# A change to a kernel

A Trainium2 kernel in Tile for eight cores. Each change is traced through the code before it is run; then its result is given, and at the end why.

## The inputs

From the reference program:

~~~python
D_MODEL = 1024
BATCH = 1
SEQ = 512
DEPTH = 1
LRU_WIDTH = D_MODEL // 2
LRU_BLOCKS = 8
LRU_BLOCK = LRU_WIDTH // LRU_BLOCKS
CONV_WIDTH = 4
LRU_C = 8.0
NSA_HEADS = 8
HEAD_DIM = 64
NSA_WIDTH = NSA_HEADS * HEAD_DIM
NSA_KV_HEADS = 2
NSA_GROUP = NSA_HEADS // NSA_KV_HEADS
KV_WIDTH = NSA_KV_HEADS * HEAD_DIM
N_BRANCH = 3
CMP_STRIDE = 16
CMP_BLOCK = 2 * CMP_STRIDE
CMP_HIDDEN = 256
SEL_BLOCK = 64
SEL_TOPK = 16
WINDOW = 512
Q_BLOCK = 128
SEL_Q_CHUNK = 16
MIX_WIDTH = LRU_WIDTH + NSA_WIDTH
IN_SPLITS = (LRU_WIDTH, LRU_WIDTH, NSA_WIDTH, KV_WIDTH, KV_WIDTH, KV_WIDTH, KV_WIDTH, KV_WIDTH, KV_WIDTH, N_BRANCH * NSA_HEADS, NSA_WIDTH)
IN_WIDTH = sum(IN_SPLITS)
ATTN_SCALE = HEAD_DIM ** -0.5
NEG_INF = -1e30
FORCE = 1e6
EPS = 1e-6
kernel_name = 'hymba_rglru_nsa_alibi_adaln_block'
~~~

The reference program's inputs, by name, type and shape, before any split over the cores:

~~~text
x: bfloat16 [1, 512, 1024]
c: bfloat16 [1, 1024]
w_ada: bfloat16 [1, 1024, 3072]
b_ada: bfloat16 [1, 3072]
norm_g: bfloat16 [1, 1024]
w_in: bfloat16 [1, 1024, 2840]
conv_w: bfloat16 [1, 4, 512]
conv_b: bfloat16 [1, 512]
w_rg_a: bfloat16 [1, 8, 64, 64]
b_rg_a: bfloat16 [1, 512]
w_rg_x: bfloat16 [1, 8, 64, 64]
b_rg_x: bfloat16 [1, 512]
lru_lambda: bfloat16 [1, 512]
cmp_pos_k: bfloat16 [1, 32, 64]
cmp_w1_k: bfloat16 [1, 2048, 256]
cmp_w2_k: bfloat16 [1, 256, 64]
cmp_pos_v: bfloat16 [1, 32, 64]
cmp_w1_v: bfloat16 [1, 2048, 256]
cmp_w2_v: bfloat16 [1, 256, 64]
g_q: bfloat16 [1, 64]
g_k_cmp: bfloat16 [1, 64]
g_k_slc: bfloat16 [1, 64]
g_k_win: bfloat16 [1, 64]
g_out_lru: bfloat16 [1, 512]
g_out_nsa: bfloat16 [1, 512]
w_out: bfloat16 [1, 1024, 1024]
~~~

## The kernel

This version passes the check below. Parts that the changes do not touch are left out, as marked.

~~~python
# ... lines 1 to 5 stand in the diff
F32 = mybir.dt.float32
FR = mybir.dt.float32r
OP = mybir.AluOpType
AF = mybir.ActivationFunctionType
# ... lines 10 to 15 stand in the diff
        "b_ada": (None, ALL),
        "conv_w": (None, None, ALL),
        "conv_b": (None, ALL),
        "w_rg_a": (None, ALL, None, None),
        "b_rg_a": (None, ALL),
        "w_rg_x": (None, ALL, None, None),
        "b_rg_x": (None, ALL),
        "lru_lambda": (None, ALL),
        "cmp_w1_k": (None, None, ("core_b", "hbm")),
        "cmp_w1_v": (None, None, ("core_b", "hbm")),
        "g_out_lru": (None, ALL),
        "g_out_nsa": (None, ALL),
    }
def kernel(tc, ins, outs):
    nc = tc.nc
    out = outs[0]
    V, S, G, PE = nc.vector, nc.scalar, nc.gpsimd, nc.tensor
    def act(o, i, f, bias=None, scale=None, accum=None):
        kw = {}
        if bias is not None:
            kw["bias"] = bias
        if scale is not None:
            kw["scale"] = scale
        if accum is not None:
            kw["accum_out"] = accum
        return S.activation(out=o, in_=i, func=f, **kw)
    def ts(o, i, s1, s2, op0, op1=None):
        if op1 is None:
            return V.tensor_scalar(out=o, in0=i, scalar1=s1, scalar2=None, op0=op0)
        return V.tensor_scalar(out=o, in0=i, scalar1=s1, scalar2=s2, op0=op0, op1=op1)
    def tt(o, a, b, op):
        return V.tensor_tensor(out=o, in0=a, in1=b, op=op)
    def stt(o, a, s, b, op0, op1):
        return V.scalar_tensor_tensor(out=o, in0=a, scalar=s, in1=b, op0=op0, op1=op1)
    def mm(o, l, r, start, stop, skip=False):
        if skip:
            return PE.matmul(out=o, lhsT=l, rhs=r, start=start, stop=stop, skip_group_check=True)
        return PE.matmul(out=o, lhsT=l, rhs=r, start=start, stop=stop)
    with (
        tc.sbuf_pool(name="sb", bufs=1) as sb,
        tc.sbuf_pool(name="wk", bufs=3) as wk,
        tc.psum_pool(name="pt", bufs=2) as pt,
        tc.psum_pool(name="pm", bufs=6) as pm,
    ):
        ALLENG = {mybir.EngineType.SP, mybir.EngineType.Pool, mybir.EngineType.PE, mybir.EngineType.Activation, mybir.EngineType.DVE}
# ... lines 61 to 64 left out
        gnr = sb.tile([128, 64], BF, name="gnr")
# ... lines 66 to 70 left out
        w_vz = sb.tile([128, 8, 216], BF, name="w_vz")
# ... lines 72 to 74 left out
        wol = sb.tile([128, 4, 1024], BF, name="wol")
        won = sb.tile([128, 4, 1024], BF, name="won")
        wg = sb.tile([128, 2, 128], BF, name="wg")
        xr = sb.tile([128, 512], BF, name="xr")
# ... lines 79 to 82 left out
        idf = sb.tile([128, 128], F32, name="idf")
        def tpose(o, i, n):
            PE.transpose(o, i, idn[0:n, 0:n])
        def tposef(o, i, n):
            PE.transpose(o, i, idf[0:n, 0:n])
        cau = sb.tile([128, 128], BF, name="cau")
        cmk = sb.tile([128, 4, 31], BF, name="cmk")
        val = sb.tile([128, 4], F32, name="val")
        slp = sb.tile([128, 8], F32, name="slp")
        slc = sb.tile([128, 1], F32, name="slc")
        ones = sb.tile([128, 128], BF, name="ones")
        zer = sb.tile([128, 64], BF, name="zer")
        qkT = sb.tile([65, 3, 512], FR, name="qkT")
        kcT = sb.tile([65, 32], FR, name="kcT")
# ... lines 97 to 99 left out
        epst = sb.tile([128, 1], F32, name="epst")
# ... lines 101 to 105 left out
        modf = mod[:].rearrange("p a b -> p (a b)")
        hT = sb.tile([128, 8, 512], BF, name="hT")
# ... lines 108 to 111 left out
        VN = ["conv_b", "b_rg_a", "b_rg_x", "lru_lambda", "g_q", "g_k_slc", "g_k_win", "g_k_cmp", "g_out_lru"]
        def vload(eng, nm):
            n = 4 + VN.index(nm)
            eng.dma_start(out=vecs[n:n + 1], in_=ins[nm][0].unsqueeze(0).unsqueeze(0).to_broadcast([1, 2, 64]))
        def sumsq(eng, i, lo, hi, o):
            junk = wk.tile([128, 1024], BF, name="junk")
            if eng is S:
                act(junk[:, lo:hi], xt[:, i, lo:hi], AF.Square, accum=o)
            else:
                V.scalar_tensor_tensor(out=junk[:, lo:hi], in0=xt[:, i, lo:hi], scalar=1.0, in1=xt[:, i, lo:hi], op0=OP.mult, op1=OP.mult, accum_out=o)
        def rstd(i, n):
            act(rsx[:, i:i + n], ssx[:, i:i + n], AF.Ln, bias=epst[:], scale=1.0 / 1024)
            act(rsx[:, i:i + n], rsx[:, i:i + n], AF.Exp, scale=-0.5)
        def xdiag(i):
            ts(dgx[:, i, :], idn[:], rsx[:, i:i + 1], None, OP.mult)
# ... lines 127 to 131 left out
        S.preload_act_table_set("natural_log_exp_and_others")
        S.dma_start(out=rows[0:8, :], in_=ins["norm_g"][0].rearrange("(r p) -> r p", p=128))
        S.dma_start(out=rows[8:11, :], in_=ins["b_ada"][0].rearrange("(r p) -> r p", p=128))
# ... lines 135 to 147 left out
        G.memset(idn[:], 0.0)
        G.affine_select(out=idn[:], in_=idn[:], compare_op=OP.not_equal, fill=1.0, base=0, pattern=[[-1, 128]], channel_multiplier=1)
        for h in range(8):
            G.memset(slp[:, h:h + 1], 2.0 ** (-(h + 1)))
        G.memset(epst[:], EPS)
        G.memset(al[0:64, 0:1], 0.0)
        G.iota(al[64:65, :], pattern=[[1, 512]], base=-256, channel_multiplier=0, allow_small_or_imprecise_dtypes=True)
        G.iota(alc[64:65, :], pattern=[[16, 31]], base=31 - 256, channel_multiplier=0, allow_small_or_imprecise_dtypes=True)
        G.dma_start(out=vecs[0:4], in_=ins["conv_w"][0].unsqueeze(1).to_broadcast([4, 2, 64]))
        for nm in VN[:7]:
            vload(G, nm)
        G.memset(wg[:], 0.0)
        ts(c1[:], cT[:], -1.0, 80.0, OP.mult, OP.min)
        act(c1[:], c1[:], AF.Exp)
        ts(c1[:], c1[:], 1.0, None, OP.add)
        V.reciprocal(out=c1[:], in_=c1[:])
        tt(c1[:], c1[:], cT[:], OP.mult)
        V.tensor_copy(out=sc[:, :, 0], in_=c1[:])
        tt(sc[:, :, 1], c1[:], sc[:, :, 0], OP.subtract)
        V.tensor_copy(out=idf[:], in_=idn[:])
        V.tensor_copy(out=slc[:], in_=slp[:, bass.ds(pdv, 1)])
        for b in (0, 1):
            ts(qkT[64:65, b, :], al[64:65, :], slc[64:65, :], None, OP.mult)
        ts(kcT[:, 31:32], al[0:65, 0:1], 0.0, None, OP.mult)
        ts(kcT[64:65, 0:31], alc[64:65, :], slc[64:65, :], None, OP.mult)
        with tc.collective(replica_groups=GROUPS, shared_outs=[mod[:]], sems=1) as cc:
            (rs,) = cc.sems
# ... lines 175 to 178 left out
            pmod = pt.tile([128, 512], F32, name="tp")
            for k in range(8):
                if k == 4:
                    ptr = pt.tile([128, 1024], BF, name="tp")
# ... lines 183 to 188 left out
            n = cc.remote_dma_broadcast_einops(mod[:], modm[:], remote_sem=rs, repeat="R p f -> S p R f")
            cc.wait_inc(rs, n, acquire=[mod[:]])
        px = [pm.tile([128, 512], F32, name="mm") for _ in range(6)] + [pt.tile([128, 512], F32, name="tp") for _ in range(2)]
        sumsq(S, 0, 0, 1024, ssx[:, 0:1])
        sumsq(V, 1, 0, 1024, ssx[:, 1:2])
        V.tensor_copy(out=w_l[0:1, 0, 0, 0:1], in_=ssx[0:1, 1:2])
# ... lines 195 to 223 left out
        G.dma_start(out=posr[0:16, :], in_=ins["cmp_pos_k"][0].rearrange("(a b) d -> a (b d)", b=2))
        G.dma_start(out=posr[16:32, :], in_=ins["cmp_pos_v"][0].rearrange("(a b) d -> a (b d)", b=2))
        G.dma_start(out=gnr[:], in_=ins["g_out_nsa"][0].unsqueeze(0).to_broadcast([128, 64]))
        G.tensor_scalar(out=qkT[64:65, 2, :], in0=al[64:65, :], scalar1=0.0, scalar2=1.0, op0=OP.mult, op1=OP.add)
        G.memset(val[:], 1.0)
        G.affine_select(out=val[:], in_=val[:], compare_op=OP.is_ge, fill=0.0, base=-31, pattern=[[128, 4]], channel_multiplier=1)
        G.memset(cmk[:], 0.0)
        G.affine_select(out=cmk[:], in_=cmk[:], compare_op=OP.is_ge, fill=NEG, base=-31, pattern=[[128, 4], [-16, 31]], channel_multiplier=1)
# ... lines 232 to 242 left out
        col = {nm: vc_[:, 4 + n:5 + n] for n, nm in enumerate(VN)}
        gqk = sb.tile([64, 3], F32, name="gqk")
        sp8 = sb.tile([128, 1], F32, name="sp8")
        spa = sb.tile([128, 2], F32, name="spa")
        def small_vecs():
            ptv = pt.tile([128, 1024], BF, name="tp")
# ... lines 249 to 259 left out
            ptv = pt.tile([128, 1024], BF, name="tp")
            tpose(ptv[:, 0:32], posr[:], 32)
            V.tensor_copy(out=posc[:], in_=ptv[:, 0:32])
        vv = sb.tile([128, 4, 2, 64], BF, name="vv")
        zz = sb.tile([128, 4, 88], F32, name="zz")
        pqs, rqs, qns, sqs = {}, {}, {}, {}
        def qk_mm(i):
            pqs[i] = pq = pm.tile([128, 512], F32, name="mm")
            for k in range(8):
                mm(pq[:, 0:192], hT[:, k, i * 128:(i + 1) * 128], w_qk[:, k, :], k == 0, k == 7)
        def pq3(i):
            return pqs[i][:, 0:192].rearrange("p (a b) -> p a b", b=64)
        def qk_sq(i):
            sqs[i] = sq = sb.tile([128, 3, 64], F32, name=f"sq{i}")
            act(sq[:], pq3(i), AF.Square)
        def qk_red(i):
            rqs[i] = rq = sb.tile([128, 3], F32, name=f"rq{i}")
            V.tensor_reduce(out=rq[:], in_=sqs[i][:], axis=AX.X, op=OP.add)
# ... lines 278 to 281 left out
        def qk_n(i):
            qns[i] = qn = sb.tile([128, 3, 64], F32, name=f"qn{i}")
            tt(qn[:], pq3(i), rqs[i][:].unsqueeze(2).to_broadcast([128, 3, 64]), OP.mult)
        def qk_t(i):
            pqt = pt.tile([128, 512], F32, name="tp")
# ... lines 287 to 292 left out
            pv = pm.tile([128, 512], F32, name="mm")
# ... lines 294 to 297 left out
        keo = sb.tile([128, 2, 256], BF, name="keo")
        pks = [pm.tile([128, 512], F32, name="mm") for _ in range(2)]
        plx = pm.tile([128, 512], F32, name="mm")
# ... lines 301 to 310 left out
        sg = sb.tile([128, 2, 256], F32, name="sg")
        la = sb.tile([128, 256], F32, name="la")
        av = sb.tile([128, 256], F32, name="av")
        om = sb.tile([128, 256], F32, name="om")
        ix = sb.tile([128, 256], F32, name="ix")
        hs = sb.tile([128, 256], F32, name="hs")
        hl = sb.tile([128, 1], F32, name="hl")
        zc = sb.tile([128, 256], F32, name="zc")
        zs = sb.tile([128, 256], F32, name="zs")
        sqh = sb.tile([128, 4, 2, 64], BF, name="sqh")
        ssl = sb.tile([128, 8], F32, name="ssl")
        yl = sb.tile([64, 8, 64], BF, name="yl")
        yla = sb.tile([128, 4, 64], BF, name="yla")
        sla = sb.tile([128, 8], F32, name="sla")
        box = {}
        def conv(j):
            stt(xc[:] if j < 3 else xcb[:], plx[:, j:j + 256], vc_[:, j:j + 1], xc[:], OP.mult, OP.add)
        def lru_gates_mm():
            box["g"] = pg = pm.tile([128, 2, 256], F32, name="mm")
            for t in range(2):
                mm(pg[:, t, :], wg[:, t, :], xcb[:], True, True)
# ... lines 332 to 338 left out
        def lru_z_mm():
            box["z"] = pz = pm.tile([128, 512], F32, name="mm")
# ... lines 341 to 349 left out
        def lru_ss():
            pss = [pm.tile([128, 512], F32, name="mm") for _ in range(2)]
            for hh in range(2):
                hp = hh * 64
                for s in range(4):
                    mm(pss[hh][:, s:s + 1], sqh[hp:hp + 64, s].rearrange("p a b -> p (a b)"), ones[hp:hp + 64, 0:1], True, True, True)
            for hh in range(2):
                V.tensor_copy(out=ssl[:, hh * 4:hh * 4 + 4], in_=pss[hh][:, 0:4])
# ... lines 358 to 361 left out
        hidE = sb.tile([128, 8, 31], BF, name="hidE")
        def mlp_mm():
            pb = pm.tile([128, 512], F32, name="mm")
# ... lines 365 to 367 left out
            ph = pm.tile([128, 512], F32, name="mm")
            for j in range(16):
                for kv, w1 in ((0, w1k), (1, w1v)):
                    mm(ph[kv * 64:kv * 64 + 64, 0:31], w1[:, j, :], keo[:, kv, j:j + 241:8], j == 0, j == 15)
            V.tensor_copy(out=hb[:], in_=pb[:, 0:1])
            ts(z[:], ph[:, 0:31], hb[:], None, OP.add)
        def gelu_a():
            tt(ga[:], z[:], z[:], OP.mult)
            ts(ga[:], ga[:], 0.044715, 1.0, OP.mult, OP.add)
            stt(ga[:], ga[:], -1.5957691216057308, z[:], OP.mult, OP.mult)
            ts(ga[:], ga[:], 80.0, None, OP.min)
            act(ga[:], ga[:], AF.Exp)
        def gelu_b():
            ts(ga[:], ga[:], 1.0, None, OP.add)
            V.reciprocal(out=ga[:], in_=ga[:])
            tt(hid[:], ga[:], z[:], OP.mult)
        sz = sb.tile([128, 4, 88], F32, name="sz")
        gl = sb.tile([128, 4, 3], F32, name="gl")
        zn = sb.tile([128, 4, 64], F32, name="zn")
        def sig3(o, i):
            act(o, i, AF.Exp, scale=-1.0)
            act(o, o, AF.Ln, bias=1.0)
            act(o, o, AF.Exp, scale=-1.0)
        su4 = sb.tile([128, 4, 2], F32, name="su4")
        cf4 = sb.tile([128, 4, 2], F32, name="cf4")
        o4 = sb.tile([128, 4, 64], F32, name="o4")
        yb4 = sb.tile([128, 4, 64], BF, name="yb4")
        ssn4 = sb.tile([128, 4], F32, name="ssn4")
        yn = sb.tile([64, 8, 64], BF, name="yn")
        yna = sb.tile([128, 4, 64], BF, name="yna")
        ssn = sb.tile([128, 8], F32, name="ssn")
        sna = sb.tile([128, 8], F32, name="sna")
        pss_, nms, pes, pts, pTs, pavs = {}, {}, {}, {}, {}, {}
        def a_s(i, b):
            nk = (i + 1) * 128
            pss_[i, b] = ps = pm.tile([128, 512], F32, name="mm")
            mm(ps[:, 0:nk], qkT[:, 2, i * 128:(i + 1) * 128], qkT[:, b, 0:nk], True, False, True)
            mm(ps[:, nk - 128:nk], idn[:], cau[:], False, True, True)
        def a_max(i, b):
            nk = (i + 1) * 128
            nms[i, b] = nm = sb.tile([128, 1], F32, name=f"nm{i}{b}")
            V.tensor_reduce(out=nm[:], in_=pss_[i, b][:, 0:nk], axis=AX.X, op=OP.max, negate=True)
        def a_exp(i, b):
            nk = (i + 1) * 128
            pes[i, b] = pe = sb.tile([128, 512], BF, name=f"pe{i}{b}")
            act(pe[:, 0:nk], pss_[i, b][:, 0:nk], AF.Exp, bias=nms[i, b][:], accum=su4[:, i, b:b + 1])
        def a_t(i, b):
            pts[i, b] = ptt = pt.tile([128, 1024], BF, name="tp")
            for j in range(i + 1):
                tpose(ptt[:, j * 128:(j + 1) * 128], pes[i, b][:, j * 128:(j + 1) * 128], 128)
        def a_cp(i, b, eng):
            nk = (i + 1) * 128
            pTs[i, b] = pT = sb.tile([128, 512], BF, name=f"pT{i}{b}")
            if eng is V:
                V.tensor_copy(out=pT[:, 0:nk], in_=pts[i, b][:, 0:nk])
            else:
                act(pT[:, 0:nk], pts[i, b][:, 0:nk], AF.Copy)
        def a_cf(i):
            V.reciprocal(out=cf4[:, i], in_=su4[:, i])
            tt(cf4[:, i], cf4[:, i], gl[:, i, 1:3], OP.mult)
        def a_av(i, b):
            if b == 0:
                pavs[i] = pm.tile([128, 512], F32, name="mm")
            for j in range(i + 1):
                mm(pavs[i][:, b * 64:(b + 1) * 64], pTs[i, b][:, j * 128:(j + 1) * 128], vv[:, j, b, :], b == 0 and j == 0, j == i, True)
        def a_o(i, first=None):
            if first is None:
                act(o4[:, i], pavs[i][:, 0:64], AF.Copy, scale=cf4[:, i, 0:1])
            else:
                stt(o4[:, i], pavs[i][:, 0:64], cf4[:, i, 0:1], first, OP.mult, OP.add)
            stt(o4[:, i], pavs[i][:, 64:128], cf4[:, i, 1:2], o4[:, i], OP.mult, OP.add)
        def a_sq(i):
            osq = sb.tile([128, 64], F32, name=f"osq{i}")
            act(osq[:], o4[:, i], AF.Square, accum=ssn4[:, i:i + 1])
        def a_y(i, n):
            tt(yb4[:, i:i + n], o4[:, i:i + n], zn[:, i:i + n], OP.mult)
        def a_yt(i, n, eng):
            pyt = pt.tile([128, 1024], BF, name="tp")
            for j in range(n):
                tpose(pyt[0:64, j * 128:(j + 1) * 128], yb4[:, i + j], 128)
            dst = yn[:, 2 * i:2 * i + 2 * n, :].rearrange("p a b -> p (a b)")
            if eng is V:
                V.tensor_copy(out=dst, in_=pyt[0:64, 0:128 * n])
            else:
                act(dst, pyt[0:64, 0:128 * n], AF.Copy)
        hsel = sb.tile([128, 4, 31], BF, name="hsel")
        vcm = sb.tile([31, 64], BF, name="vcm")
        ksq = sb.tile([31, 64], F32, name="ksq")
        kss = sb.tile([31, 1], F32, name="kss")
        kcn = sb.tile([31, 64], F32, name="kcn")
        cm = sb.tile([128, 4], F32, name="cm")
        ce = sb.tile([128, 4, 31], F32, name="ce")
        cp = sb.tile([128, 4, 31], BF, name="cp")
        cpT = sb.tile([31, 512], BF, name="cpT")
        oc = sb.tile([128, 4, 64], F32, name="oc")
        def c_kv():
            V.tensor_copy(out=hsel[:], in_=hidE[:, bass.ds((pdv // 4) * 4, 4), :])
            box["k"] = pkc = pm.tile([128, 512], F32, name="mm")
            for q in range(4):
                mm(pkc[0:31, 0:64], hsel[0:64, q, :], w2[0:64, q, :], q == 0, q == 3)
            box["v"] = pvc = pm.tile([128, 512], F32, name="mm")
            for q in range(4):
                mm(pvc[0:31, 0:64], hsel[64:128, q, :], w2[64:128, q, :], q == 0, q == 3)
            act(ksq[:], pkc[0:31, 0:64], AF.Square, accum=kss[:])
            act(kss[:], kss[:], AF.Ln, bias=epst[0:31], scale=1.0 / 64)
            act(kss[:], kss[:], AF.Exp, scale=-0.5)
        def c_kn():
            V.tensor_copy(out=vcm[:], in_=box["v"][0:31, 0:64])
            ts(kcn[:], box["k"][0:31, 0:64], kss[:], None, OP.mult)
        def c_kt():
            pct = pt.tile([128, 512], F32, name="tp")
            tposef(pct[0:64, 0:31], kcn[:], 31)
            ts(kcT[0:64, 0:31], pct[0:64, 0:31], gqk[:, 2:3], None, OP.mult)
        def c_s():
            psc = pm.tile([128, 512], F32, name="mm")
            box["s"] = pscv = psc[:, 0:128].rearrange("p (a b) -> p a b", a=4)
            for i in range(4):
                mm(pscv[:, i, :], qkT[:, 2, i * 128:(i + 1) * 128], kcT[:], True, False, True)
                mm(pscv[:, i, 0:31], idn[:], cmk[:, i, :], False, True, True)
        def c_max():
            V.tensor_reduce(out=cm[:], in_=box["s"][:, :, 0:31], axis=AX.X, op=OP.max)
            tt(ce[:], box["s"][:, :, 0:31], cm[:].unsqueeze(2).to_broadcast([128, 4, 31]), OP.subtract)
            act(cp[:], ce[:], AF.Exp)
        def c_t():
            box["t"] = pcp = pt.tile([128, 1024], BF, name="tp")
            for i in range(4):
                tpose(pcp[0:31, i * 128:(i + 1) * 128], cp[:, i, :], 128)
        def c_sum():
            V.tensor_reduce(out=cm[:], in_=cp[:], axis=AX.X, op=OP.add)
            V.reciprocal(out=cm[:], in_=cm[:])
            tt(cm[:], cm[:], val[:], OP.mult)
            tt(cm[:], cm[:], gl[:, :, 0], OP.mult)
        def c_cp():
            act(cpT[:], box["t"][0:31, 0:512], AF.Copy)
        def c_av():
            box["c"] = pcv = pm.tile([128, 512], F32, name="mm")
            for i in range(4):
                mm(pcv[:, i * 64:(i + 1) * 64], cpT[:, i * 128:(i + 1) * 128], vcm[:], i == 0, True, True)
        def c_oc():
            tt(oc[:], box["c"][:, 0:256].rearrange("p (a b) -> p a b", a=4), cm[:].unsqueeze(2).to_broadcast([128, 4, 64]), OP.mult)
        gb = sb.tile([128, 512], F32, name="gb")
        rl = sb.tile([128, 1], F32, name="rl")
# ... lines 510 to 517 stand in the diff
            for k in range(8):
                hp = (k // 4) * 64
                mm(pgb[hp:hp + 64, (k % 4) * 128:(k % 4) * 128 + 128], ones[:, 0:64], dgg[:, k, :], True, True, True)
            act(gb[:], pgb[:], AF.Copy)
        def rowrms(o, src):
            V.tensor_reduce(out=o, in_=src, axis=AX.X, op=OP.add)
            act(o, o, AF.Ln, bias=epst[:], scale=1.0 / 512)
            act(o, o, AF.Exp, scale=-0.5)
        def outproj(y, w):
            p = pm.tile([128, 512], F32, name="mm")
            for r in range(4):
                for hh in range(2):
                    mm(p[hh * 64:hh * 64 + 64, :], y[:, r, :], w[:, r, hh * 512:(hh + 1) * 512], r == 0, r == 3)
            return p
        box2 = {}
        def opencoll(outs_, k):
            box2["cm"] = cmgr = tc.collective(replica_groups=GROUPS, shared_outs=outs_, sems=k)
            box2["cc"] = cmgr.__enter__()
        def uncoll():
            box2["cm"].__exit__(None, None, None)
        for k in range(3):
            cmp_mm(k)
        mm(plx[0:64, 0:3], zer[:, 0:64], zer[:, 0:3], True, False, True)
        for k in range(3):
            lx_mm(k)
        for k in range(3, 8):
            cmp_mm(k)
            lx_mm(k)
        nc.sync.dma_start(out=w2[0:64], in_=ins["cmp_w2_k"][0].rearrange("(q p) c -> p q c", p=64))
        nc.sync.dma_start(out=w2[64:128], in_=ins["cmp_w2_v"][0].rearrange("(q p) c -> p q c", p=64))
        for hh in range(2):
            nc.sync.dma_start(out=xr[hh * 64:hh * 64 + 64, :], in_=ins["x"][0, bass.ds(psp * 64, 64), hh * 512:(hh + 1) * 512])
# ... lines 550 to 640 stand in the diff
        act(av[:], la[:], AF.Exp)
# ... lines 642 to 651 stand in the diff
        n = cc.remote_dma_broadcast_einops(hidE[:], hid[:], remote_sem=cc.sems[0], repeat="R p f -> S p R f")
# ... lines 653 to 832 stand in the diff
        a_y(0, 2)
        a_sq(0)
        a_sq(1)
        pyt01 = pt.tile([128, 1024], BF, name="tp")
        for j in range(2):
            tpose(pyt01[0:64, j * 128:(j + 1) * 128], yb4[:, 0 + j], 128)
        act(yn[:, 0:4, :].rearrange("p a b -> p (a b)"), pyt01[0:64, 0:256], AF.Copy)
        pss = pm.tile([128, 512], F32, name="mm")
        for h in range(2):
            mm(pss[:, h * 4:h * 4 + 4], sel[:, h].rearrange("p a b -> p (a b)"), ssn4[:], h == 0, True, True)
        V.tensor_copy(out=ssn[:].rearrange("p (i h) -> p h i", h=2), in_=pss[:, 0:8].rearrange("p (h i) -> p h i", h=2))
        cc = box2["cc"]
        n1 = cc.remote_dma_broadcast_einops(yna[:], yn[:], remote_sem=cc.sems[0], rearrange="R (p q) S f -> S (R p) q f", sizes={"q": 4})
        n2 = cc.remote_dma_broadcast_einops(sna[:].unsqueeze(2), ssn[:].unsqueeze(2), remote_sem=cc.sems[1], rearrange="R p S f -> S p R f")
# ... lines 847 to 861 stand in the diff
~~~

## The check

Each version is built for the chip and then run in the instruction-level simulator with its race detector on. The run must end, and the outputs must be finite and agree with the reference within bounds. A version can fail by a data race, a semaphore race, a deadlock, NaN or inf, wrong values, a read of memory that it has not written, or a refusal by the build. The simulator fills memory that was never written with NaN and refuses most reads of bytes that still belong to an earlier tile. Tile gives a tile its slot at its first write; tiles of one tag take their slots in the order in which the code first writes them, while other ready work may be reordered; a deadlock over slots is found when the kernel is built.

## Change 1, to the kernel above

~~~diff
--- before.py
+++ after.py
@@ -1,5 +1,6 @@
 from concourse import mybir
 import concourse.bass as bass
+from concourse.libnrt import PhysicalAddress, get_dma_mask_from_physical, logical_to_physical_core_id
 GROUPS = [list(range(8))]
 ALL = ("core_a", "core_b", "hbm")
 BF = mybir.dt.bfloat16
@@ -10,6 +11,9 @@
 AX = mybir.AxisListType
 NEG = -1e30
 EPS = 1e-6
+NQ = 1
+QW = 512 // NQ
+NE = 2
 def input_shard_spec():
     return {
         "w_ada": (None, None, ALL),
@@ -510,8 +514,8 @@
         rn = sb.tile([128, 1], F32, name="rn")
         base = sb.tile([128, 512], F32, name="base")
         f1 = sb.tile([128, 512], F32, name="f1")
-        res = sb.tile([128, 512], BF, name="res")
-        rall = sb.tile([128, 8, 512], BF, name="rall")
+        ress = [sb.tile([128, QW], BF, name=f"res{q}") for q in range(NQ)]
+        ralls = [sb.tile([128, 8, QW], BF, name=f"rall{q}") for q in range(NQ)]
         dgg = sb.tile([128, 8, 128], BF, name="dgg")
         def gate_rows():
             pgb = pm.tile([128, 512], F32, name="mm")
@@ -550,91 +554,91 @@
         nc.sync.dma_start(out=wol[:], in_=ins["w_out"][0, 0:512, :].rearrange("(p q) c -> p q c", q=4))
         ptv = pt.tile([128, 1024], BF, name="tp")
         tpose(ptv[:, 0:13], vecs[0:13].rearrange("a b c -> a (b c)"), 13)
+        act(keo[:, 1, :], pks[1][:, 0:256], AF.Copy)
+        opencoll([hidE[:]], 1)
+        qk_mm(2)
         act(keo[:, 0, :], pks[0][:, 0:256], AF.Copy)
-        opencoll([hidE[:]], 1)
-        qk_mm(0)
-        act(keo[:, 1, :], pks[1][:, 0:256], AF.Copy)
         V.tensor_copy(out=vc_[:, 0:13], in_=ptv[:, 0:13])
         stt(spa[:, 1:2], col["lru_lambda"], -1.0, col["lru_lambda"], OP.mult, OP.max)
         ts(spa[:, 0:1], col["lru_lambda"], -1.0, 0.0, OP.mult, OP.max)
         act(xc[:], plx[:, 0:256], AF.Identity, bias=col["conv_b"], scale=vc_[:, 0:1])
         ts(gqk[:], vc_[0:64, 9:12], col["g_q"][0:64], 0.125, OP.mult, OP.mult)
         qk_mm(1)
-        G.tensor_scalar(out=dgg[:, 2, :], in0=idf[:], scalar1=modf[:, 18:19], scalar2=None, op0=OP.mult)
+        G.tensor_scalar(out=dgg[:, 6, :], in0=idf[:], scalar1=modf[:, 22:23], scalar2=None, op0=OP.mult)
         act(spa[:, 1:2], spa[:, 1:2], AF.Exp, scale=-1.0)
         act(spa[:, 1:2], spa[:, 1:2], AF.Ln, bias=1.0)
         conv(1)
-        qk_sq(0)
-        G.tensor_scalar(out=dgg[:, 1, :], in0=idf[:], scalar1=modf[:, 17:18], scalar2=None, op0=OP.mult)
+        qk_sq(2)
+        G.tensor_scalar(out=dgg[:, 5, :], in0=idf[:], scalar1=modf[:, 21:22], scalar2=None, op0=OP.mult)
         ptp = pt.tile([128, 1024], BF, name="tp")
         tpose(ptp[:, 0:32], posr[:], 32)
         conv(2)
-        qk_mm(3)
+        qk_mm(0)
         qk_sq(1)
         V.tensor_copy(out=posc[:], in_=ptp[:, 0:32])
+        G.tensor_scalar(out=dgg[:, 7, :], in0=idf[:], scalar1=modf[:, 23:24], scalar2=None, op0=OP.mult)
+        conv(3)
+        qk_mm(3)
+        tt(sp8[:], spa[:, 0:1], spa[:, 1:2], OP.add)
+        qk_red(1)
+        G.tensor_scalar(out=dgg[:, 2, :], in0=idf[:], scalar1=modf[:, 18:19], scalar2=None, op0=OP.mult)
+        qk_sq(0)
+        ts(sp8[:], sp8[:], -8.0, None, OP.mult)
+        qk_red(2)
+        act(rqs[1][:], rqs[1][:], AF.Ln, bias=epst[:], scale=1.0 / 64)
+        lru_gates_mm()
+        G.tensor_scalar(out=dgg[:, 1, :], in0=idf[:], scalar1=modf[:, 17:18], scalar2=None, op0=OP.mult)
+        qk_red(0)
+        act(rqs[1][:], rqs[1][:], AF.Exp, scale=-0.5)
+        qk_sq(3)
+        pv2 = pm.tile([128, 512], F32, name="mm")
+        for k in range(8):
+            mm(pv2[:, 0:216], hT[:, k, 256:384], w_vz[:, k, :], k == 0, k == 7)
+        ts(sg[:, 0, :], box["g"][:, 0, :], col["b_rg_a"], -40.0, OP.add, OP.max)
+        act(rqs[0][:], rqs[0][:], AF.Ln, bias=epst[:], scale=1.0 / 64)
         G.tensor_scalar(out=dgg[:, 4, :], in0=idf[:], scalar1=modf[:, 20:21], scalar2=None, op0=OP.mult)
-        conv(3)
-        qk_mm(2)
-        tt(sp8[:], spa[:, 0:1], spa[:, 1:2], OP.add)
-        qk_red(0)
-        G.tensor_scalar(out=dgg[:, 5, :], in0=idf[:], scalar1=modf[:, 21:22], scalar2=None, op0=OP.mult)
-        qk_sq(3)
-        ts(sp8[:], sp8[:], -8.0, None, OP.mult)
-        qk_red(1)
-        act(rqs[0][:], rqs[0][:], AF.Ln, bias=epst[:], scale=1.0 / 64)
-        lru_gates_mm()
-        G.tensor_scalar(out=dgg[:, 3, :], in0=idf[:], scalar1=modf[:, 19:20], scalar2=None, op0=OP.mult)
+        act(rqs[2][:], rqs[2][:], AF.Ln, bias=epst[:], scale=1.0 / 64)
+        ts(sg[:, 1, :], box["g"][:, 1, :], col["b_rg_x"], -40.0, OP.add, OP.max)
+        act(rqs[0][:], rqs[0][:], AF.Exp, scale=-0.5)
+        act(rqs[2][:], rqs[2][:], AF.Exp, scale=-0.5)
+        G.tensor_scalar(out=dgg[:, 0, :], in0=idf[:], scalar1=modf[:, 16:17], scalar2=None, op0=OP.mult)
         qk_red(3)
-        act(rqs[0][:], rqs[0][:], AF.Exp, scale=-0.5)
-        qk_sq(2)
-        pv0 = pm.tile([128, 512], F32, name="mm")
-        for k in range(8):
-            mm(pv0[:, 0:216], hT[:, k, 0:128], w_vz[:, k, :], k == 0, k == 7)
-        act(rqs[1][:], rqs[1][:], AF.Ln, bias=epst[:], scale=1.0 / 64)
-        ts(sg[:, 0, :], box["g"][:, 0, :], col["b_rg_a"], -40.0, OP.add, OP.max)
-        G.tensor_scalar(out=dgg[:, 0, :], in0=idf[:], scalar1=modf[:, 16:17], scalar2=None, op0=OP.mult)
-        act(rqs[3][:], rqs[3][:], AF.Ln, bias=epst[:], scale=1.0 / 64)
-        ts(sg[:, 1, :], box["g"][:, 1, :], col["b_rg_x"], -40.0, OP.add, OP.max)
-        act(rqs[3][:], rqs[3][:], AF.Exp, scale=-0.5)
-        act(rqs[1][:], rqs[1][:], AF.Exp, scale=-0.5)
-        G.tensor_scalar(out=dgg[:, 7, :], in0=idf[:], scalar1=modf[:, 23:24], scalar2=None, op0=OP.mult)
-        qk_red(2)
         pb = pm.tile([128, 512], F32, name="mm")
         for j in range(16):
             mm(pb[0:64, 0:1], w1k[:, j, :], posc[:, j:j + 1], j == 0, j == 15)
             mm(pb[64:128, 0:1], w1v[:, j, :], posc[:, 16 + j:17 + j], j == 0, j == 15)
         act(sg[:], sg[:], AF.Exp, scale=-1.0)
-        qk_n(3)
-        G.tensor_scalar(out=dgg[:, 6, :], in0=idf[:], scalar1=modf[:, 22:23], scalar2=None, op0=OP.mult)
+        qk_n(1)
+        G.tensor_scalar(out=dgg[:, 3, :], in0=idf[:], scalar1=modf[:, 19:20], scalar2=None, op0=OP.mult)
         qk_n(0)
         ph = pm.tile([128, 512], F32, name="mm")
         for j in range(16):
             for kv, w1 in ((0, w1k), (1, w1v)):
                 mm(ph[kv * 64:kv * 64 + 64, 0:31], w1[:, j, :], keo[:, kv, j:j + 241:8], j == 0, j == 15)
         act(sg[:], sg[:], AF.Ln, bias=1.0)
-        qk_n(1)
+        qk_n(2)
         V.tensor_copy(out=hb[:], in_=pb[:, 0:1])
-        ts(zz[:, 0, :], pv0[:, 128:216], -40.0, None, OP.max)
+        ts(zz[:, 2, :], pv2[:, 128:216], -40.0, None, OP.max)
         lru_z_mm()
         act(sg[:], sg[:], AF.Exp, scale=-1.0)
         ts(z[:], ph[:, 0:31], hb[:], None, OP.add)
         tt(ga[:], z[:], z[:], OP.mult)
         ts(ga[:], ga[:], 0.044715, 1.0, OP.mult, OP.add)
-        act(rqs[2][:], rqs[2][:], AF.Ln, bias=epst[:], scale=1.0 / 64)
+        act(rqs[3][:], rqs[3][:], AF.Ln, bias=epst[:], scale=1.0 / 64)
         stt(ga[:], ga[:], -1.5957691216057308, z[:], OP.mult, OP.mult)
         G.tensor_tensor(out=ix[:], in0=sg[:, 1, :], in1=xcb[:], op=OP.mult)
         ts(ga[:], ga[:], 80.0, None, OP.min)
-        act(rqs[2][:], rqs[2][:], AF.Exp, scale=-0.5)
+        act(rqs[3][:], rqs[3][:], AF.Exp, scale=-0.5)
         ts(la[:], sg[:, 0, :], sp8[:], -1e-7, OP.mult, OP.min)
-        pqt0 = pt.tile([128, 512], F32, name="tp")
+        pqt2 = pt.tile([128, 512], F32, name="tp")
         for b in (2, 0, 1):
-            tposef(pqt0[0:64, b * 128:(b + 1) * 128], qns[0][:, b, :], 128)
-        act(vv[:, 0], pv0[:, 0:128].rearrange("p (a b) -> p a b", b=64), AF.Copy)
+            tposef(pqt2[0:64, b * 128:(b + 1) * 128], qns[2][:, b, :], 128)
+        act(vv[:, 2], pv2[:, 0:128].rearrange("p (a b) -> p a b", b=64), AF.Copy)
         act(ga[:], ga[:], AF.Exp)
         lru_z_ts()
-        pqt3 = pt.tile([128, 512], F32, name="tp")
+        pqt1 = pt.tile([128, 512], F32, name="tp")
         for b in (2, 0, 1):
-            tposef(pqt3[0:64, b * 128:(b + 1) * 128], qns[3][:, b, :], 128)
+            tposef(pqt1[0:64, b * 128:(b + 1) * 128], qns[1][:, b, :], 128)
         act(om[:], la[:], AF.Exp, scale=2.0)
         ts(ga[:], ga[:], 1.0, None, OP.add)
         V.reciprocal(out=ga[:], in_=ga[:])
@@ -642,10 +646,10 @@
         pv3 = pm.tile([128, 512], F32, name="mm")
         for k in range(8):
             mm(pv3[:, 0:216], hT[:, k, 384:512], w_vz[:, k, :], k == 0, k == 7)
-        qk_n(2)
+        qk_n(3)
         act(om[:], om[:], AF.Ln, bias=1.0, scale=-1.0)
         tt(hid[:], ga[:], z[:], OP.mult)
-        tt(qkT[0:64, 0:2, 384:512], pqt3[0:64, 0:256].rearrange("p (a b) -> p a b", a=2),
+        tt(qkT[0:64, 0:2, 128:256], pqt1[0:64, 0:256].rearrange("p (a b) -> p a b", a=2),
            gqk[:, 0:2].unsqueeze(2).to_broadcast([64, 2, 128]), OP.mult)
         act(zs[:], zc[:], AF.Exp, scale=-1.0)
         cc = box2["cc"]
@@ -653,180 +657,180 @@
         cc.wait_inc(cc.sems[0], n, acquire=[hidE[:]])
         uncoll()
         act(om[:], om[:], AF.Exp, scale=0.5)
-        tt(qkT[0:64, 0:2, 0:128], pqt0[0:64, 0:256].rearrange("p (a b) -> p a b", a=2),
+        tt(qkT[0:64, 0:2, 256:384], pqt2[0:64, 0:256].rearrange("p (a b) -> p a b", a=2),
            gqk[:, 0:2].unsqueeze(2).to_broadcast([64, 2, 128]), OP.mult)
         opencoll([yla[:], sla[:]], 2)
-        pv2 = pm.tile([128, 512], F32, name="mm")
+        pv0 = pm.tile([128, 512], F32, name="mm")
         for k in range(8):
-            mm(pv2[:, 0:216], hT[:, k, 256:384], w_vz[:, k, :], k == 0, k == 7)
+            mm(pv0[:, 0:216], hT[:, k, 0:128], w_vz[:, k, :], k == 0, k == 7)
         act(zs[:], zs[:], AF.Ln, bias=1.0)
         ts(zz[:, 3, :], pv3[:, 128:216], -40.0, None, OP.max)
+        act(qkT[0:64, 2, 256:384], pqt2[0:64, 256:384], AF.Copy)
+        act(zs[:], zs[:], AF.Exp, scale=-1.0)
+        pqt3 = pt.tile([128, 512], F32, name="tp")
+        for b in (2, 0, 1):
+            tposef(pqt3[0:64, b * 128:(b + 1) * 128], qns[3][:, b, :], 128)
+        G.tensor_tensor(out=ix[:], in0=ix[:], in1=om[:], op=OP.mult)
+        act(qkT[0:64, 2, 128:256], pqt1[0:64, 256:384], AF.Copy)
+        ts(zz[:, 0, :], pv0[:, 128:216], -40.0, None, OP.max)
+        act(vv[:, 0], pv0[:, 0:128].rearrange("p (a b) -> p a b", b=64), AF.Copy)
+        stt(zc[:], zc[:], col["g_out_lru"], zs[:], OP.mult, OP.mult)
+        pqt0 = pt.tile([128, 512], F32, name="tp")
+        for b in (2, 0, 1):
+            tposef(pqt0[0:64, b * 128:(b + 1) * 128], qns[0][:, b, :], 128)
+        act(vv[:, 3], pv3[:, 0:128].rearrange("p (a b) -> p a b", b=64), AF.Copy)
         act(qkT[0:64, 2, 384:512], pqt3[0:64, 256:384], AF.Copy)
-        act(zs[:], zs[:], AF.Exp, scale=-1.0)
-        pqt2 = pt.tile([128, 512], F32, name="tp")
-        for b in (2, 0, 1):
-            tposef(pqt2[0:64, b * 128:(b + 1) * 128], qns[2][:, b, :], 128)
-        G.tensor_tensor(out=ix[:], in0=ix[:], in1=om[:], op=OP.mult)
-        act(qkT[0:64, 2, 0:128], pqt0[0:64, 256:384], AF.Copy)
-        ts(zz[:, 2, :], pv2[:, 128:216], -40.0, None, OP.max)
-        act(vv[:, 2], pv2[:, 0:128].rearrange("p (a b) -> p a b", b=64), AF.Copy)
-        stt(zc[:], zc[:], col["g_out_lru"], zs[:], OP.mult, OP.mult)
-        pqt1 = pt.tile([128, 512], F32, name="tp")
-        for b in (2, 0, 1):
-            tposef(pqt1[0:64, b * 128:(b + 1) * 128], qns[1][:, b, :], 128)
-        act(vv[:, 3], pv3[:, 0:128].rearrange("p (a b) -> p a b", b=64), AF.Copy)
-        act(qkT[0:64, 2, 256:384], pqt2[0:64, 256:384], AF.Copy)
-        tt(qkT[0:64, 0:2, 256:384], pqt2[0:64, 0:256].rearrange("p (a b) -> p a b", a=2),
+        tt(qkT[0:64, 0:2, 384:512], pqt3[0:64, 0:256].rearrange("p (a b) -> p a b", a=2),
            gqk[:, 0:2].unsqueeze(2).to_broadcast([64, 2, 128]), OP.mult)
         pv1 = pm.tile([128, 512], F32, name="mm")
         for k in range(8):
             mm(pv1[:, 0:216], hT[:, k, 128:256], w_vz[:, k, :], k == 0, k == 7)
-        act(qkT[0:64, 2, 128:256], pqt1[0:64, 256:384], AF.Copy)
+        act(qkT[0:64, 2, 0:128], pqt0[0:64, 256:384], AF.Copy)
         V.tensor_tensor_scan(out=hs[0:64], data0=av[0:64], data1=ix[0:64], initial=0.0, op0=OP.mult, op1=OP.add)
         V.tensor_copy(out=hsel[:], in_=hidE[:, bass.ds((pdv // 4) * 4, 4), :])
-        a_s(0, 1)
+        pgb = pm.tile([128, 512], F32, name="mm")
+        for k in range(8):
+            hp = (k // 4) * 64
+            mm(pgb[hp:hp + 64, (k % 4) * 128:(k % 4) * 128 + 128], ones[:, 0:64], dgg[:, k, :], True, True, True)
         V.tensor_copy(out=hl[64:128], in_=hs[0:64, 255:256])
         V.tensor_tensor_scan(out=hs[64:128], data0=av[64:128], data1=ix[64:128], initial=hl[64:128], op0=OP.mult, op1=OP.add)
         act(vv[:, 1], pv1[:, 0:128].rearrange("p (a b) -> p a b", b=64), AF.Copy)
         pkc = pm.tile([128, 512], F32, name="mm")
         for q in range(4):
             mm(pkc[0:31, 0:64], hsel[0:64, q, :], w2[0:64, q, :], q == 0, q == 3)
-        a_s(0, 0)
-        act(ksq[:], pkc[0:31, 0:64], AF.Square, accum=kss[:])
+        tt(qkT[0:64, 0:2, 0:128], pqt0[0:64, 0:256].rearrange("p (a b) -> p a b", a=2),
+           gqk[:, 0:2].unsqueeze(2).to_broadcast([64, 2, 128]), OP.mult)
         pvc = pm.tile([128, 512], F32, name="mm")
         for q in range(4):
             mm(pvc[0:31, 0:64], hsel[64:128, q, :], w2[64:128, q, :], q == 0, q == 3)
-        tt(qkT[0:64, 0:2, 128:256], pqt1[0:64, 0:256].rearrange("p (a b) -> p a b", a=2),
-           gqk[:, 0:2].unsqueeze(2).to_broadcast([64, 2, 128]), OP.mult)
-        pgb = pm.tile([128, 512], F32, name="mm")
-        for k in range(8):
-            hp = (k // 4) * 64
-            mm(pgb[hp:hp + 64, (k % 4) * 128:(k % 4) * 128 + 128], ones[:, 0:64], dgg[:, k, :], True, True, True)
-        act(kss[:], kss[:], AF.Ln, bias=epst[0:31], scale=1.0 / 64)
+        act(sqh[:], hs[:].rearrange("p (a b) -> p a b", a=4).unsqueeze(2).to_broadcast([128, 4, 2, 64]), AF.Square)
         G.tensor_tensor(out=yl[:, 4:8, :].rearrange("p a b -> p (a b)"), in0=hs[64:128, :], in1=zc[64:128, :], op=OP.mult)
-        act(sqh[:], hs[:].rearrange("p (a b) -> p a b", a=4).unsqueeze(2).to_broadcast([128, 4, 2, 64]), AF.Square)
         V.tensor_tensor(out=yl[:, 0:4, :].rearrange("p a b -> p (a b)"), in0=hs[0:64, :], in1=zc[0:64, :], op=OP.mult)
+        a_s(3, 1)
         ts(zz[:, 1, :], pv1[:, 128:216], -40.0, None, OP.max)
-        act(kss[:], kss[:], AF.Exp, scale=-0.5)
-        a_max(0, 1)
-        a_s(3, 1)
-        a_max(0, 0)
-        act(sz[:], zz[:], AF.Exp, scale=-1.0)
-        ts(kcn[:], pkc[0:31, 0:64], kss[:], None, OP.mult)
+        act(ksq[:], pkc[0:31, 0:64], AF.Square, accum=kss[:])
         V.tensor_copy(out=vcm[:], in_=pvc[0:31, 0:64])
-        a_exp(0, 1)
+        act(gb[:], pgb[:], AF.Copy)
         V.tensor_copy(out=won[0:1, 0, 0:1], in_=hsel[0:1, 0, 0:1])
         nc.sync.dma_start(out=won[:], in_=ins["w_out"][0, 512:1024, :].rearrange("(p q) c -> p q c", q=4))
-        pct = pt.tile([128, 512], F32, name="tp")
-        tposef(pct[0:64, 0:31], kcn[:], 31)
+        a_s(3, 0)
         a_max(3, 1)
-        a_s(3, 0)
-        a_exp(0, 0)
-        act(sz[:], sz[:], AF.Ln, bias=1.0)
+        act(kss[:], kss[:], AF.Ln, bias=epst[0:31], scale=1.0 / 64)
+        act(sz[:], zz[:], AF.Exp, scale=-1.0)
+        pssl1 = pm.tile([128, 512], F32, name="mm")
+        for s in range(4):
+            mm(pssl1[:, s:s + 1], sqh[64:128, s].rearrange("p a b -> p (a b)"), ones[64:128, 0:1], True, True, True)
         pssl0 = pm.tile([128, 512], F32, name="mm")
         for s in range(4):
             mm(pssl0[:, s:s + 1], sqh[0:64, s].rearrange("p a b -> p (a b)"), ones[0:64, 0:1], True, True, True)
-        ts(kcT[0:64, 0:31], pct[0:64, 0:31], gqk[:, 2:3], None, OP.mult)
-        pssl1 = pm.tile([128, 512], F32, name="mm")
-        for s in range(4):
-            mm(pssl1[:, s:s + 1], sqh[64:128, s].rearrange("p a b -> p (a b)"), ones[64:128, 0:1], True, True, True)
         a_max(3, 0)
+        act(kss[:], kss[:], AF.Exp, scale=-0.5)
+        a_s(2, 1)
         a_exp(3, 1)
-        c_s()
+        ts(kcn[:], pkc[0:31, 0:64], kss[:], None, OP.mult)
+        V.tensor_copy(out=ssl[:, 0:4], in_=pssl0[:, 0:4])
         V.tensor_copy(out=ssl[:, 4:8], in_=pssl1[:, 0:4])
-        V.tensor_copy(out=ssl[:, 0:4], in_=pssl0[:, 0:4])
-        act(sz[:], sz[:], AF.Exp, scale=-1.0)
-        V.reciprocal(out=cf4[:, 0], in_=su4[:, 0])
+        a_exp(3, 0)
+        a_s(2, 0)
+        a_max(2, 1)
         cc = box2["cc"]
         n1 = cc.remote_dma_broadcast_einops(yla[:], yl[:], remote_sem=cc.sems[0], rearrange="R (p q) S f -> S (R p) q f", sizes={"q": 4})
         n2 = cc.remote_dma_broadcast_einops(sla[:].unsqueeze(2), ssl[:].unsqueeze(2), remote_sem=cc.sems[1], rearrange="R p S f -> S p R f")
         cc.wait_inc(cc.sems[0], n1, acquire=[yla[:]])
         cc.wait_inc(cc.sems[1], n2, acquire=[sla[:]])
         uncoll()
-        a_s(2, 1)
-        a_exp(3, 0)
-        V.tensor_reduce(out=cm[:], in_=box["s"][:, :, 0:31], axis=AX.X, op=OP.max)
-        G.tensor_tensor(out=zn[:], in0=zz[:, :, 0:64], in1=sz[:, :, 0:64], op=OP.mult)
-        a_s(2, 0)
-        tt(ce[:], box["s"][:, :, 0:31], cm[:].unsqueeze(2).to_broadcast([128, 4, 31]), OP.subtract)
-        a_max(2, 1)
-        act(gb[:], pgb[:], AF.Copy)
+        pct = pt.tile([128, 512], F32, name="tp")
+        tposef(pct[0:64, 0:31], kcn[:], 31)
         a_s(1, 1)
-        G.tensor_tensor(out=zn[:], in0=zn[:], in1=gnr[:].unsqueeze(1).to_broadcast([128, 4, 64]), op=OP.mult)
+        opencoll([yna[:], sna[:]], 2)
         a_max(2, 0)
+        act(sz[:], sz[:], AF.Ln, bias=1.0)
         a_s(1, 0)
         a_exp(2, 1)
+        ts(kcT[0:64, 0:31], pct[0:64, 0:31], gqk[:, 2:3], None, OP.mult)
+        a_s(0, 1)
+        a_max(1, 1)
+        a_s(0, 0)
+        a_exp(2, 0)
+        a_max(1, 0)
         a_t(3, 1)
-        a_max(1, 1)
-        opencoll([yna[:], sna[:]], 2)
+        a_max(0, 1)
+        c_s()
+        a_max(0, 0)
+        a_exp(1, 1)
+        V.reciprocal(out=cf4[:, 3], in_=su4[:, 3])
+        V.reciprocal(out=cf4[:, 2], in_=su4[:, 2])
+        a_exp(1, 0)
+        a_t(3, 0)
+        V.tensor_reduce(out=cm[:], in_=box["s"][:, :, 0:31], axis=AX.X, op=OP.max)
+        a_exp(0, 1)
+        tt(ce[:], box["s"][:, :, 0:31], cm[:].unsqueeze(2).to_broadcast([128, 4, 31]), OP.subtract)
+        pl = outproj(yla, wol)
+        a_exp(0, 0)
+        a_cp(3, 0, V)
         act(cp[:], ce[:], AF.Exp)
-        a_t(3, 0)
-        a_max(1, 0)
-        a_exp(2, 0)
+        V.reciprocal(out=cf4[:, 1], in_=su4[:, 1])
+        a_cp(3, 1, S)
+        V.reciprocal(out=cf4[:, 0], in_=su4[:, 0])
+        V.tensor_reduce(out=rl[:], in_=sla[:], axis=AX.X, op=OP.add)
         V.tensor_reduce(out=cm[:], in_=cp[:], axis=AX.X, op=OP.add)
+        V.reciprocal(out=cm[:], in_=cm[:])
+        act(sz[:], sz[:], AF.Exp, scale=-1.0)
+        tt(cm[:], cm[:], val[:], OP.mult)
+        act(rl[:], rl[:], AF.Ln, bias=epst[:], scale=1.0 / 512)
         V.tensor_copy(out=gl[:], in_=sz[:, :, 64:88].rearrange("p i (a b) -> p i a b", b=8)[:, :, :, bass.ds(pdv, 1)].rearrange("p i a o -> p i (a o)"))
-        a_cp(3, 0, V)
-        a_exp(1, 1)
-        V.reciprocal(out=cm[:], in_=cm[:])
+        G.tensor_tensor(out=zn[:], in0=zz[:, :, 0:64], in1=sz[:, :, 0:64], op=OP.mult)
+        act(rl[:], rl[:], AF.Exp, scale=-0.5)
+        c_t()
+        tt(cf4[:, 1], cf4[:, 1], gl[:, 1, 1:3], OP.mult)
         tt(cf4[:, 0], cf4[:, 0], gl[:, 0, 1:3], OP.mult)
-        c_t()
-        tt(cm[:], cm[:], val[:], OP.mult)
-        a_exp(1, 0)
-        V.reciprocal(out=cf4[:, 3], in_=su4[:, 3])
         tt(cm[:], cm[:], gl[:, :, 0], OP.mult)
-        V.reciprocal(out=cf4[:, 2], in_=su4[:, 2])
+        tt(cf4[:, 2], cf4[:, 2], gl[:, 2, 1:3], OP.mult)
         tt(cf4[:, 3], cf4[:, 3], gl[:, 3, 1:3], OP.mult)
-        tt(cf4[:, 2], cf4[:, 2], gl[:, 2, 1:3], OP.mult)
-        pl = outproj(yla, wol)
-        V.tensor_reduce(out=rl[:], in_=sla[:], axis=AX.X, op=OP.add)
+        stt(base[:], pl[:], rl[:], gb[:], OP.mult, OP.mult)
+        a_t(2, 1)
         c_cp()
-        V.reciprocal(out=cf4[:, 1], in_=su4[:, 1])
-        tt(cf4[:, 1], cf4[:, 1], gl[:, 1, 1:3], OP.mult)
-        a_cp(3, 1, S)
-        act(rl[:], rl[:], AF.Ln, bias=epst[:], scale=1.0 / 512)
-        act(rl[:], rl[:], AF.Exp, scale=-0.5)
-        a_t(2, 1)
-        stt(base[:], pl[:], rl[:], gb[:], OP.mult, OP.mult)
-        a_t(1, 1)
-        c_av()
-        a_cp(2, 1, S)
+        G.tensor_tensor(out=zn[:], in0=zn[:], in1=gnr[:].unsqueeze(1).to_broadcast([128, 4, 64]), op=OP.mult)
         a_av(3, 0)
         a_av(3, 1)
+        tt(base[:], base[:], xr[:], OP.add)
+        a_cp(2, 1, S)
+        a_t(1, 1)
+        a_t(2, 0)
         a_cp(1, 1, S)
-        tt(base[:], base[:], xr[:], OP.add)
-        a_t(2, 0)
+        c_av()
+        a_cp(2, 0, V)
+        a_t(1, 0)
         c_oc()
-        a_t(1, 0)
-        stt(o4[:, 3], pavs[3][:, 0:64], cf4[:, 3, 0:1], oc[:, 3], OP.mult, OP.add)
-        a_cp(2, 0, V)
-        a_cp(1, 0, V)
         a_t(0, 1)
-        stt(o4[:, 3], pavs[3][:, 64:128], cf4[:, 3, 1:2], o4[:, 3], OP.mult, OP.add)
         a_av(2, 0)
         a_av(2, 1)
+        a_cp(1, 0, V)
         a_cp(0, 1, S)
-        a_y(3, 1)
-        a_sq(3)
+        stt(o4[:, 3], pavs[3][:, 0:64], cf4[:, 3, 0:1], oc[:, 3], OP.mult, OP.add)
         a_t(0, 0)
+        stt(o4[:, 3], pavs[3][:, 64:128], cf4[:, 3, 1:2], o4[:, 3], OP.mult, OP.add)
         a_av(1, 0)
         a_av(1, 1)
         stt(o4[:, 2], pavs[2][:, 0:64], cf4[:, 2, 0:1], oc[:, 2], OP.mult, OP.add)
         a_cp(0, 0, V)
-        pyt3 = pt.tile([128, 1024], BF, name="tp")
-        for j in range(1):
-            tpose(pyt3[0:64, j * 128:(j + 1) * 128], yb4[:, 3 + j], 128)
+        a_sq(3)
         stt(o4[:, 2], pavs[2][:, 64:128], cf4[:, 2, 1:2], o4[:, 2], OP.mult, OP.add)
         act(o4[:, 1], pavs[1][:, 0:64], AF.Copy, scale=cf4[:, 1, 0:1])
         a_av(0, 0)
         a_av(0, 1)
+        a_y(3, 1)
         a_y(2, 1)
         a_sq(2)
-        V.tensor_copy(out=yn[:, 6:8, :].rearrange("p a b -> p (a b)"), in_=pyt3[0:64, 0:128])
+        pyt3 = pt.tile([128, 1024], BF, name="tp")
+        for j in range(1):
+            tpose(pyt3[0:64, j * 128:(j + 1) * 128], yb4[:, 3 + j], 128)
+        stt(o4[:, 1], pavs[1][:, 64:128], cf4[:, 1, 1:2], o4[:, 1], OP.mult, OP.add)
+        act(o4[:, 0], pavs[0][:, 0:64], AF.Copy, scale=cf4[:, 0, 0:1])
         pyt2 = pt.tile([128, 1024], BF, name="tp")
         for j in range(1):
             tpose(pyt2[0:64, j * 128:(j + 1) * 128], yb4[:, 2 + j], 128)
-        stt(o4[:, 1], pavs[1][:, 64:128], cf4[:, 1, 1:2], o4[:, 1], OP.mult, OP.add)
-        act(o4[:, 0], pavs[0][:, 0:64], AF.Copy, scale=cf4[:, 0, 0:1])
+        V.tensor_copy(out=yn[:, 6:8, :].rearrange("p a b -> p (a b)"), in_=pyt3[0:64, 0:128])
         act(yn[:, 4:6, :].rearrange("p a b -> p (a b)"), pyt2[0:64, 0:128], AF.Copy)
         stt(o4[:, 0], pavs[0][:, 64:128], cf4[:, 0, 1:2], o4[:, 0], OP.mult, OP.add)
         tt(o4[:, 0:2], o4[:, 0:2], oc[:, 0:2], OP.add)
@@ -847,15 +851,27 @@
         cc.wait_inc(cc.sems[0], n1, acquire=[yna[:]])
         cc.wait_inc(cc.sems[1], n2, acquire=[sna[:]])
         uncoll()
-        with tc.collective(replica_groups=GROUPS, shared_outs=[rall[:]], sems=1) as cc:
-            (rs,) = cc.sems
+        with tc.collective(replica_groups=GROUPS, shared_outs=[t[:] for t in ralls], sems=NQ) as cc:
             pn = outproj(yna, won)
             rowrms(rn[:], sna[:])
-            stt(f1[:], pn[:], rn[:], gb[:], OP.mult, OP.mult)
-            tt(res[:], f1[:], base[:], OP.add)
-            n = cc.remote_dma_broadcast_einops(rall[:], res[:], remote_sem=rs, repeat="R p f -> S p R f")
-            cc.wait_inc(rs, n, acquire=[rall[:]])
-        ov = out[0].rearrange("(r t) (h n) -> h t r n", t=64, h=2)
-        nc.sync.dma_start(out=ov[0], in_=rall[0:64])
-        S.dma_start(out=ov[1], in_=rall[64:128])
+            for q in range(NQ):
+                cs = slice(q * QW, (q + 1) * QW)
+                stt(f1[:, cs], pn[:, cs], rn[:], gb[:, cs], OP.mult, OP.mult)
+                tt(ress[q][:], f1[:, cs], base[:, cs], OP.add)
+            for arm in tc.SwitchCoreId([mybir.EngineType.Pool]):
+                me = arm.logical % 8
+                root = logical_to_physical_core_id(arm.logical % 128 - me, arm.node_id_4, trn_type="TRN2")
+                pa = PhysicalAddress.from_phys(root)
+                mask = get_dma_mask_from_physical(arm.pa.phys, root)
+                eng = [e for e in range(16) if mask >> e & 1]
+                use = sum(1 << e for e in eng[:NE])
+                for q in range(NQ):
+                    cc.remote_dma(ralls[q][:, me, :], ress[q][:], remote_sem=cc.sems[q], pid=pa.pnc, routing_id=pa.rid, dma_engine_mask=use)
+                if me == 0:
+                    for q in range(NQ):
+                        cc.wait_inc(cc.sems[q], 8 * NE, acquire=[ralls[q][:]])
+        ov = out[0].rearrange("(r t) (h q n) -> q h t r n", t=64, h=2, q=NQ)
+        for q in range(NQ):
+            nc.sync.dma_start(out=ov[q, 0], in_=ralls[q][0:64])
+            S.dma_start(out=ov[q, 1], in_=ralls[q][64:128])
         manual.__exit__(None, None, None)
~~~

### Trace

1. The diff in order.
   - Imports add `PhysicalAddress`, `get_dma_mask_from_physical` and `logical_to_physical_core_id`; constants are `NQ = 1`, `QW = 512`, `NE = 2`.
   - `res` and `rall` become the one-element lists `ress` and `ralls`, with shapes [128, 512] and [128, 8, 512].
   - The middle hunks reorder the Q/K blocks from 0,1,3,2 to 2,1,0,3. They permute the `dgg` columns, rename `pv*` and `pqt*`, move `pgb`, run attention as 3,2,1,0, and move `gl`, `cf4`, `rl` and the `sz` stages. Tags are "mm" (6 slots) and "tp" (2 slots).
   - The output tail moves `pyt3` after `a_y(2, 1)`.
   - The last hunk replaces the broadcast with `cc.remote_dma` to one root, a wait inside `if me == 0`, and a new view `ov`.

2. Space: `res` was 512 x 2 = 1024 bytes per partition and `rall` 8192. With `QW = 512` the new lists hold the same totals, so nothing grows.

3. Tag "mm", first part. The printed order is `pks` (2), `plx`, pq2, pq1, pq0, pq3, g, `pv2`, `pb`, `ph`, z, `pv3`, `pv0`, `pv1`. The seventh, pq3, needs a release: both `keo` copies stand before it. g takes the other `pks` slot. `pv2` takes `plx`'s slot after `conv(3)`, on which g also depends through `xcb`. `pb` takes g's slot after the two `sg` reads. `ph` follows `qk_n(1)` and `qk_n(0)`, and z follows `qk_n(2)`. `pv3` has the slot of `pb` or `ph`. No holder waits on a later tile here.

4. Tag "mm", second part: `pgb`, `pkc`, `pvc`, s31, s30, `pssl1`, `pssl0`, s21, s20. Before s21 the holders are `pkc`, s31, s30, `pssl1` and `pssl0`, since `vcm` and `gb` have been copied out; s21 makes six. s20 follows `a_exp(3, 1)`, `kcn` and both `ssl` copies, so slots are free. By `c_s()` the possible holders are s20, s11, s10, s01 and s00, with s21 and s30 already consumed; `psc` is the sixth. `pl` follows `a_exp(2, 0)`, `a_exp(1, 1)` and `a_exp(1, 0)`. From there `pavs[3]`, `pcv`, `pavs[2]`, `pavs[1]`, `pavs[0]` make five beside `pl`, which `stt(base[:], pl[:], ...)` releases earlier. No slot cycle appears.

5. Tag "tp": `ptv`, `ptp`, `pqt2`, `pqt1`, `pqt3`, `pqt0`, `pct`, t31, t30, `c_t`, t21, t11, t20, t10, t01, t00, `pyt3`, `pyt2`, `pyt01`. Does `pqt3` wait on its own successor? Both readers of `pqt2` precede it, the last being `act(qkT[0:64, 2, 256:384], pqt2...)`. `pqt0` follows the last read of `pqt1`. t30 follows the `kcT` read of `pct`. `c_t` follows both copies of block 3. t11 follows `c_cp()` and `a_cp(2, 1, S)`. t00 follows `a_cp(1, 0, V)` and `a_cp(0, 1, S)`. `pyt2` needs one slot beside `pyt3`, and `a_cp(0, 0, V)` has released t00.

6. Could `a_s(3, 1)` read unwritten keys? It takes `qkT[:, 1, 0:512]`. The writes are 128:256 from `pqt1`, 256:384 from `pqt2`, 384:512 from `pqt3` and 0:128 from `pqt0`; the last stands after `pkc` and before `a_s(3, 1)`. The query slices of row group 2 are written before it too. Rows 64 were made earlier. All columns have a writer.

7. Other moved reads. `gl` is taken after the third `sz` activation, and every `cf4` product follows `gl`. `cm` is multiplied by `val` and then by `gl[:, :, 0]`, still before `c_oc`. `base` uses `gb` and `rl` after both exist. `o4[:, 3]` begins from `oc[:, 3]` after `c_oc()`; `o4[:, 0:2]` receives `oc` by the unchanged `tt`. `dgg` columns 0 to 7 use `modf` 16 to 23, each once, before `pgb` reads all eight. Bank-wide clearing is described by the Trainium skill's PSUM page: a first matmul clears written bits, not data. The `pgb` and `pssl` pieces each use a single start matmul on disjoint columns or quadrants, so none later accumulates onto a cleared partial sum.

8. Final arithmetic: for q = 0, `cs` is 0:512, giving the same `f1` and `ress[0]` as before. The view `(h q n)` with q = 1 gives `ov[0, 0]` as t, r, n = 64, 8, 512, matching `ralls[0][0:64]`.

9. Semaphore count: each arm with `me` 0 to 7 sends once to `ralls[0][:, me, :]` on the root. `eng[:NE]` selects at most two engines. The root waits for 8 x 2 = 16. The Trainium skill's DMA page says each participating engine's last descriptor is an ordered increment after its data; under that counting, two per sender for eight senders is exactly 16, with the root itself among them. No partial subset reaches 16. How this `remote_dma` counts and the mask's population lie in library lines that are not printed.

10. Could a sender overwrite the root's buffer early? `ralls` is named in `shared_outs`, as `rall` was, and has only this one use. The eight destinations are disjoint in the second index. On the root, `acquire=[ralls[q][:]]` precedes both stores.

11. What do cores 1 to 7 store? The destinations are addressed through `pa` of `root`, so their own `ralls[0]` receives nothing, yet both `dma_start` lines lie outside `if me == 0`. There, fresh bytes, which the simulator fills with NaN, go to those cores' `out`. It is a plain DMA, and `ralls` is alone in its tag in a one-buffer pool, so no earlier tile owns the bytes. Whether seven extra copies of `out` are compared is not settled by the printed lines. Every core formerly wrote the complete result, so one core's copy suffices if one is taken; core 0's copy is complete. This place stays open.

12. Weighing: the reorder leaves no slot cycle, no late producer and no lost term. The count of 16 matches eight senders on two engines. The riskiest new access is the store of `ralls` on cores that receive nothing. For the root it is closed by `cc.wait_inc(cc.sems[q], 8 * NE, acquire=[ralls[q][:]])`; for the others only by their copy not being judged. If it is judged, a never-written read is the expected first failure. The forecast leans to a pass, with that doubt kept.

Verdict before the run: it passes the check (chance of passing: 57 in 100).

### Result

The version read memory that it had not written, or went out of bounds.

~~~text
concourse.bass_interp.WorkerFailure: Worker process crashed during simulation: 2 (exit code 1), 3 (exit code 1), 4 (exit code 1), 5 (exit code 1), 6 (exit code 1), 7 (exit code 1), 8 (exit code 1)
Worker 2 raised RuntimeError: Attempt to read data for sbuf tensor rall0_408 (id: 111) accessed memory that's uninitialized
(The other workers' errors are in this exception's `raised`, and on stderr.)
~~~

## Trying a fix

Step 11 found it: `rall0_408` is `ralls[0]`, filled only on the root. Workers 2 to 8 are likely cores 1 to 7 counted from one; their unconditional stores read unwritten bytes. Both stores belong under `if me == 0`, on Pool, the switch's only engine.

~~~diff
--- before.py
+++ after.py
@@ -869,9 +869,8 @@
                     cc.remote_dma(ralls[q][:, me, :], ress[q][:], remote_sem=cc.sems[q], pid=pa.pnc, routing_id=pa.rid, dma_engine_mask=use)
                 if me == 0:
+                    ov = out[0].rearrange("(r t) (h q n) -> q h t r n", t=64, h=2, q=NQ)
                     for q in range(NQ):
                         cc.wait_inc(cc.sems[q], 8 * NE, acquire=[ralls[q][:]])
-        ov = out[0].rearrange("(r t) (h q n) -> q h t r n", t=64, h=2, q=NQ)
-        for q in range(NQ):
-            nc.sync.dma_start(out=ov[q, 0], in_=ralls[q][0:64])
-            S.dma_start(out=ov[q, 1], in_=ralls[q][64:128])
+                        G.dma_start(out=ov[q, 0], in_=ralls[q][0:64])
+                        G.dma_start(out=ov[q, 1], in_=ralls[q][64:128])
         manual.__exit__(None, None, None)
~~~

Only the root now reads `ralls[0]`, and a dependent inside its arm waits for that arm's count of 16. The other cores issue no store, so their unwritten bytes stay unread. No tile is added. The risks are that all eight copies of `out` are judged, that local DMAs are refused in this arm, or that a hidden fault in the count appears. A pass is somewhat likelier than not. Chance of passing: 62 in 100.

The patched version passed the check.

The patch cures the fault: only the root reads `ralls[0]`, and the run ends with the count of 16 met. It was not run on a chip. It gives up the two issuing queues, SP's and the Scalar engine's, for Pool alone. The seven other cores no longer write `out` at all. The run shows that this check accepts that, not that another user of those copies would.

## Why change 1 failed

The rule comes from the stated check: a plain DMA's read of SBUF memory that was never written is a failure by itself, even when the DMA only copies the bytes out. Before the change each core's broadcast reached every core, so each `rall` was filled before its own core stored it.

On a chip the seven copies would hold arbitrary bytes. The root's output does not depend on them, so likely only the checker objects; not run.

The trace in hindsight. Step 11 found the place and gave the facts: destinations on `root` only, both stores outside `if me == 0`, and fresh bytes filled with NaN. It then asked "Whether seven extra copies of `out` are compared", which does not decide the case: the check names "a read of memory that it has not written" as a failure of its own, so the DMA that reads `ralls[q][0:64]` fails before any output is compared. "It is a plain DMA" does not excuse the read. Step 12 repeated the slip with "for the others only by their copy not being judged". The patched version passes with those copies left unwritten, so the doubt about `out` was not the obstacle.

Step 3 is right by the printed order that `pb` takes g's slot, since every `qk_n` stands after `pb`. Its line that `pv3` has the slot of `pb` or `ph` is unsupported: `qk_n(1)`, `qk_n(0)` and `qk_n(2)` free three slots, `ph` and z need only two, and both reads of `pv2` stand before `pv3` as well. No cycle follows from it. Step 9's 16 matches `8 * NE` and played no part in the failure. Step 10's "`acquire=[ralls[q][:]]` precedes both stores" is said of the root and is true there. In the failing version the other arms announce no count of their own; the join pads them up to the root's 16, which orders their stores but puts no byte into their `ralls[0]`.

To carry over. When a push to all cores becomes a push to one root, check each later read of the destination buffer that still runs on every core: under this checker, an unwritten SBUF source of a plain DMA fails at the read itself, whether or not that core's output matters.
